# A change to a kernel

A Trainium2 kernel in raw Bass. Each change is traced through the code before it is run; then its result is given, and at the end why.

## The inputs

From the reference program:

~~~python
D_MODEL = 1024
BATCH = 1
SEQ = 128
DEPTH = 2
DEC_BATCH = 1
DEC_SEQ = 1024
PAST_LEN = 128
GRID_W = 64
N_MIXERS = 2
N_HYENA = (DEPTH + 1) // 2
N_SSD = DEPTH // 2
RMS_EPS = 1e-6
HY_SHORT_W = 3
HY_EMB = 33
HY_BANDS = (HY_EMB - 1) // 2
HY_HIDDEN = 64
HY_SHORT_DECAY_FRAC = 0.3
HY_LONG_DECAY_FRAC = 1.5
HY_DECAY_TARGET = 1e-2
HY_MAX_DECAY = math.log(HY_DECAY_TARGET) / HY_SHORT_DECAY_FRAC
HY_MIN_DECAY = math.log(HY_DECAY_TARGET) / HY_LONG_DECAY_FRAC
SSD_D_INNER = 2 * D_MODEL
SSD_HEAD_DIM = 64
SSD_HEADS = SSD_D_INNER // SSD_HEAD_DIM
SSD_GROUPS = 4
SSD_STATE = 128
SSD_CONV_W = 5
SSD_CHUNK = 128
SSD_XBC = SSD_D_INNER + 2 * SSD_GROUPS * SSD_STATE
SSD_IN = SSD_D_INNER + SSD_XBC + 2 * SSD_HEADS
N_EXPERTS = 16
EXPERT_FF = 1024
EC_FACTOR = 2
kernel_name = 'hybrid_hyena_ssd_expert_choice_dit_step'
~~~

The reference program's inputs, by name, type and shape:

~~~text
x_prompt: float32 [1, 128, 1024]
x_sample: float32 [1, 1024, 1024]
state_ssd: float32 [1, 1, 2, 32, 64, 128]
c: float32 [1, 1024]
c_ctx: float32 [1024]
norm_g: float32 [2, 2, 1024]
ada_w: float32 [2, 1024, 6144]
ada_b: float32 [2, 6144]
hy_in_w: float32 [1, 1024, 3072]
hy_in_b: float32 [1, 3072]
hy_short_w: float32 [1, 3, 3072]
hy_short_b: float32 [1, 3072]
hy_f_w1: float32 [1, 33, 64]
hy_f_b1: float32 [1, 64]
hy_f_w2: float32 [1, 64, 64]
hy_f_b2: float32 [1, 64]
hy_f_w3: float32 [1, 64, 2048]
hy_f_freq: float32 [1, 64]
hy_f_bias: float32 [1, 1024]
hy_out_w: float32 [1, 1024, 1024]
ssd_in_w: float32 [1, 1024, 5184]
ssd_conv_w: float32 [1, 5, 3072]
ssd_conv_b: float32 [1, 3072]
ssd_dt_bias: float32 [1, 2, 32]
ssd_A_log: float32 [1, 2, 32]
ssd_D: float32 [1, 32]
ssd_norm_g: float32 [1, 2048]
ssd_out_w: float32 [1, 2048, 1024]
moe_router: float32 [2, 1024, 16]
moe_w_gate: float32 [2, 16, 1024, 1024]
moe_w_up: float32 [2, 16, 1024, 1024]
moe_w_down: float32 [2, 16, 1024, 1024]
final_norm_g: float32 [1024]
~~~

## The kernel

This version passes the check below. Parts that the changes do not touch are left out, as marked.

~~~python
from contextlib import ExitStack
import numpy as np
import concourse.bass as bass
from concourse import mybir
F32 = mybir.dt.float32
F32R = mybir.dt.float32r
U32 = mybir.dt.uint32
ALU = mybir.AluOpType
ACT = mybir.ActivationFunctionType
AX = mybir.AxisListType
P = 128
D = 1024
KD = D // P
TILES = 9
CTX_ROWS = 128
LAT = 1024
TOK = CTX_ROWS + LAT
CTX, LATENT = 0, 1
EPS = 1e-6
HALF = 512
HY_HID = 64
HY_EMB = 33
NFFT = 2 * LAT
HEADS = 32
# ... lines 25 to 33 left out
GAPPED = TOK + 2
# ... lines 35 to 46 left out
class Chain:
    def __init__(self, eng, sem, base=0):
        self.eng, self.sem, self.base, self.n = eng, sem, base, 0
# ... lines 50 to 53 left out
    def link(self, ins):
        self.eng.wait_ge(self.sem, self.step(ins))
class Mem:
    def __init__(self, nc, ctx, prefix=""):
        self.nc, self.ctx, self.prefix, self.sems = nc, ctx, prefix, []
        ctx.callback(self.clear)
# ... lines 60 to 62 left out
    def sb(self, name, shape, dt=F32):
        return self.ctx.enter_context(self.nc.sbuf_tensor(self.prefix + name, shape, dt))
    def psum(self, name="banks"):
        return self.ctx.enter_context(self.nc.psum_tensor(self.prefix + name, [P, 8, HALF], F32))
    def sem(self, name):
        sem = self.nc.alloc_semaphore(name=self.prefix + name)
        self.sems.append(sem)
        return sem
ADA_SLOTS = 4
ADA_K = KD // ADA_SLOTS
FRONT_PIECES = 4
F_ROW = 16
COND_PAD = 32
class Modulation:
    def __init__(self, io, keep, ring, rows, s_in, s_acc):
        self.keep, self.ring, self.rows, self.s_in, self.s_acc = keep, ring, rows, s_in, s_acc
        self.ada = io["ada_w"].rearrange("l (u k p) n -> p l u k n", p=P, u=ADA_SLOTS)
    def load(self, sp, n):
        layer, at = n // 12, n % 12 * HALF
# ... lines 82 to 85 left out
    def product(self, pe, n, out):
        for u in range(ADA_SLOTS):
            pe.wait_ge(self.s_in[u], 16 * (n + 1))
            for k in range(ADA_K):
                for j in range(4):
                    ins = pe.matmul(out[32 * j:32 * j + 32, :], self.keep["cond_t"][:, u * ADA_K + k, :],
                                    self.ring[:, u, k, j * P:(j + 1) * P],
                                    start=(u == 0 and k == 0), stop=(u == ADA_SLOTS - 1 and k == ADA_K - 1))
            ins.then_inc(self.s_acc, 1)
# ... lines 95 to 98 left out
def phase_front(nc, io, keep):
    mod = keep["modulation"]
    rows = mod.rows
    with ExitStack() as ctx:
        m = Mem(nc, ctx, "front_")
        RING = 3
# ... lines 105 to 118 stand in the diff
        s_bias = m.sem("bias_in")
        s_pad = m.sem("cond_padding_zero")
        s_ct = m.sem("cond_transposed")
        s_silu = m.sem("cond_ready")
        s_row = m.sem("piece_in_rows")
# ... lines 124 to 126 left out
        s_done = m.sem("params_kept")
# ... lines 128 to 134 left out
        s_xn = m.sem("scaled")
        s_xt = m.sem("x_transposed")
        s_ea = m.sem("evicted_act")
        s_ed = m.sem("evicted_dve")
# ... lines 139 to 145 stand in the diff
        def args(t, k):
            c = CTX if t == 0 else LATENT
            return keep["gain1"][:, 0, c, k:k + 1], keep["shift1"][:, 0, c, k:k + 1]
        with nc.Block() as block:
            @block.sync
            def _(sp):
                sp.dma_start(cond_rows[0:8, :], io["c_ctx"].rearrange("(k p) -> k p", p=P)).then_inc(s_c, 16)
                sp.dma_start(cond_rows[8:16, :], io["c"][0].rearrange("(k p) -> k p", p=P)).then_inc(s_c, 16)
                filt.load(sp)
                mod.load(sp, 0)
                for n in range(1, FRONT_PIECES):
                    mod.load(sp, n)
                for t in range(TILES):
# ... lines 159 to 161 left out
                    sp.dma_start(xr[:, b, :], src(t)).then_inc(s_x[b], 16)
# ... lines 163 to 170 left out
            def _(pool):
                for n, name in enumerate(("hy_f_b1", "hy_f_b2", "hy_f_freq")):
                    for half in range(2):
                        pool.dma_start(stage[F_ROW + n:F_ROW + n + 1, 3, half * HY_HID:(half + 1) * HY_HID], io[name]
# ... lines 175 to 179 left out
            def _(act):
# ... lines 181 to 190 left out
                    act.wait_ge(s_sq, t + 1)
                    act.activation(st[:, b, 1:2], st[:, b, 0:1], ACT.Sqrt, bias=keep["eps"][:, 0:1], scale=1.0 / D
                                   ).then_inc(s_rt, 1)
                def tile_evict(t):
# ... lines 195 to 210 stand in the diff
                    act.activation(cond_t[:, :, c], pb[:, 0, 8 * c:8 * c + 8], ACT.Silu).then_inc(s_silu, 1)
                act.wait_ge(s_rows0, 1)
                for layer in range(2):
                    for c in range(2):
# ... lines 215 to 221 stand in the diff
                        tile_stats(t + 1)
                    if 1 <= t <= TILES:
# ... lines 224 to 250 stand in the diff
                        pe.wait_ge(s_ea, 4 * (t - 1))
                        pe.wait_ge(s_ed, 4 * (t - 1))
                    for k in range(KD):
                        ins = pe.transpose(pb[:, 2 * (t % 2) + k // 4, (k % 4) * P:(k % 4 + 1) * P],
# ... lines 255 to 257 left out
            def _(dve):
# ... lines 259 to 261 left out
                ch.link(dve.memset(keep["eps"][:, :], EPS))
                dve.memset(st[:, :, :], 0.0).then_inc(s_pad, 1)
                def piece(n):
                    mod.finished(dve, n)
                    dve.tensor_tensor(rows[:, n, :], pb[:, PIECE_BANK[n], 0:P], rows[:, n, :], ALU.add).then_inc(s_row, 1)
                def tile_position(t):
                    b = t % RING
                    if 0 < t < TILES:
                        dve.wait_ge(s_x[b], 16 * (t // RING + 1))
                        dve.wait_ge(s_pos[t % 2], 16 * ((t + 1) // 2))
                        dve.tensor_tensor(xr[:, b, :], xr[:, b, :], pos[:, t % 2, :], ALU.add).then_inc(s_add, 1)
                def tile_scale(t):
# ... lines 274 to 276 left out
                    dve.wait_ge(s_rc, t + 1)
                    if t >= 2:
                        dve.wait_ge(s_xt, t - 1)
# ... lines 280 to 318 stand in the diff
                    if t >= 3:
# ... lines 320 to 325 stand in the diff
    if scale is not None:
        gains = keep["prm"][:, 3, layer * KD + ks.start:layer * KD + ks.stop]
        dve.scalar_tensor_tensor(keep["gain1"][:, layer, c, ks].rearrange("p (n j) -> p n j", j=4), scale, 1.0,
                                 gains.rearrange("p (n j) -> p n j", j=4), ALU.add, ALU.mult).then_inc(s_gain, 1)
def phase_norm(nc, io, keep, layer):
    x_rows = io["x_dram"].rearrange("(t p) d -> t p d", p=P)
    with ExitStack() as ctx:
# ... lines 333 to 337 left out
        hf = m.sb("h", [P, 2, KD, P])
        st = m.sb("stats", [P, 2, 3])
        pb = m.psum()
# ... lines 341 to 348 left out
        s_hi = m.sem("leading_ready")
        s_lo = m.sem("trailing_ready")
        h_hi, h_lo = keep["h_parts"]
# ... lines 352 to 354 left out
        with nc.Block() as block:
# ... lines 356 to 364 left out
            def _(act):
# ... lines 366 to 376 left out
                def tile_evict(t):
                    act.wait_ge(s_tr, t + 1)
                    if t >= 2:
                        act.wait_ge(s_lo, t - 1)
# ... lines 381 to 384 left out
                def tile_lead(t):
                    act.wait_ge(s_ea, 4 * t + 4)
                    act.wait_ge(s_ed, 4 * t + 4)
                    act.activation(h_hi[:, :, t * P:(t + 1) * P], hf[:, t % 2, :, :], ACT.Copy).then_inc(s_hi, 1)
# ... lines 389 to 408 left out
            def _(dve):
# ... lines 410 to 417 left out
                def tile_evict(t):
                    dve.wait_ge(s_tr, t + 1)
                    if t >= 2:
                        dve.wait_ge(s_lo, t - 1)
# ... lines 422 to 425 left out
                def tile_rest(t):
                    dve.wait_ge(s_hi, t + 1)
                    dve.tensor_tensor(h_lo[:, :, t * P:(t + 1) * P], hf[:, t % 2, :, :],
                                      h_hi[:, :, t * P:(t + 1) * P].bitcast(F32), ALU.subtract).then_inc(s_lo, 1)
# ... lines 430 to 438 left out
def hyena_weights(sp, io, keep, q):
    win = io["hy_in_w"][0].rearrange("(k p) (s j c) -> p k s j c", p=P, s=3, c=P)
    sp.dma_start(keep["hy_w"][:, q % 3, :, :], win[:, :, HY_PARTS[q % 3], q // 3, :]).then_inc(keep["s_hy_w"][q % 3], 16)
def phase_hyena_in(nc, io, keep):
    mod = keep["modulation"]
    rows = mod.rows
# ... lines 445 to 460 stand in the diff
        s_mid = m.sem("mid_tap")
        s_cv = m.sem("convolved")
        s_dve = m.sem("dve")
# ... lines 464 to 468 left out
        s_row = m.sem("piece_in_rows")
# ... lines 470 to 473 left out
        prm = keep["prm"]
        x0_dram, u_dram = io["x0_dram"], io["u_dram"]
        LAST_BLOCK = HY_TILES // 3 - 1
        LAST = 2 * 12 - FRONT_PIECES
        FIRST_1 = 12 - FRONT_PIECES
# ... lines 479 to 491 left out
        with nc.Block() as block:
            @block.sync
            def _(sp):
# ... lines 495 to 497 left out
                def vectors(layer):
                    at = 12 * layer
                    sp.wait_ge(s_row, 12 * (layer + 1) - FRONT_PIECES)
# ... lines 501 to 505 left out
                for q in range(HY_TILES):
                    if q + 3 < HY_TILES:
                        sp.wait_ge(s_lo, q + 1)
                        hyena_weights(sp, io, keep, q + 3)
                    if q + 1 < LAST:
                        mod.load(sp, q + 1 + FRONT_PIECES)
# ... lines 512 to 515 left out
                mod.finished(sp, 23)
# ... lines 517 to 519 left out
                store_x0(sp, LAST_BLOCK, keep["s_last_stored"])
                sp.wait_ge(s_ur, HY_TILES)
                store_u(sp, LAST_BLOCK, keep["s_last_stored"])
            @block.tensor
# ... lines 524 to 529 stand in the diff
                    product3(pe, lambda piece: pb[:, bank(q) + piece, 0:THIRD],
                             (split[:, q % 2, 0, :, :], split[:, q % 2, 1, :, :]), lambda w_, k: w_[:, k, :],
                             keep["h_parts"], third).then_inc(s_mm, 1)
                def turn_piece(q):
# ... lines 534 to 558 left out
            def _(act):
                def evict(q):
                    blk, n = q // 3, q % 3
                    if q < LAST:
                        act.wait_ge(s_row, q + 1)
                    else:
                        act.wait_ge(s_mm, q + 1)
# ... lines 566 to 572 left out
                    act.activation(pad[:, pd, THIRD + 3:GAPPED + 1].rearrange("p (a c) -> p a c", c=THIRD),
                                   pb[:, bank(q) + 1:bank(q) + 3, 0:THIRD], ACT.Identity, bias=bias).then_inc(s_ev, 1)
                    act.wait_ge(s_ev, q + 1)
                    act.activation(mid[:, pd, :], pad[:, pd, 1:1 + GAPPED], ACT.Identity,
                                   bias=prm[:, 2, 96 + part * 8 + blk:97 + part * 8 + blk],
                                   scale=prm[:, 2, 24 + part * 8 + blk:25 + part * 8 + blk]).then_inc(s_mid, 1)
                def lead(q):
                    act.wait_ge(keep["s_hy_w"][q % 3], 16 * (q // 3 + 1))
                    if q >= 2:
                        act.wait_ge(s_lo, q - 1)
                        act.wait_ge(s_mm, q - 1)
                    act.activation(split[:, q % 2, 0, :, :], w[:, q % 3, :, :], ACT.Copy).then_inc(s_hi, 1)
                def evict_u(blk, gos):
                    b = blk % 2
                    for go in gos:
                        tiles = ((0, 4), (4, 8), (8, 9))[go]
                        act.wait_ge(s_tr, 3 * blk + go + 1)
                        if go == 0 and blk >= 2:
                            act.wait_ge(s_us[b], 16 * (blk // 2))
# ... lines 592 to 604 stand in the diff
                        evict_u(q // 3 - 1, (2,))
                evict_u(HY_TILES // 3 - 1, (2,))
            @block.vector
            def _(dve):
                def rest(q):
                    dve.wait_ge(s_hi, q + 1)
                    dve.tensor_tensor(split[:, q % 2, 1, :, :], w[:, q % 3, :, :],
                                      split[:, q % 2, 0, :, :].bitcast(F32), ALU.subtract).then_inc(s_lo, 1)
                def piece(q):
                    n = q + FRONT_PIECES
                    mod.finished(dve, n)
                    turned = turned_piece(q)
                    if turned is not None:
                        ks = slice(4 * (turned % 2), 4 * (turned % 2) + 4)
                        cols = turned_out(q).rearrange("p (n j w) -> p n j w", n=1, j=4)
                        for c in range(2):
                            modulation_columns(dve, keep, 1, c, ks, cols[:, :, :, c] if turned < 2 else None,
                                               cols[:, :, :, c] if turned >= 2 else None, s_gain)
                    dve.tensor_tensor(rows[:, n, :], piece_out(q), rows[:, n, :], ALU.add).then_inc(s_row, 1)
                def a_rows(layer):
                    if layer == 0:
                        dve.wait_ge(s_gin, 64)
                    dve.wait_ge(s_row, 12 * layer + 10 - FRONT_PIECES)
# ... lines 628 to 640 stand in the diff
                    if q < LAST:
                        piece(q)
                    for layer in range(2):
                        if q == 12 * layer + 10 - FRONT_PIECES:
                            a_rows(layer)
                    dve.wait_ge(s_mid, q + 1)
                    first = prm[:, 2, part * 8 + blk:part * 8 + blk + 1]
                    last = prm[:, 2, 48 + part * 8 + blk:49 + part * 8 + blk]
                    ch.link(dve.scalar_tensor_tensor(mid[:, pd, :], pad[:, pd, 0:GAPPED], first, mid[:, pd, :],
# ... lines 650 to 652 left out
                    dve.scalar_tensor_tensor(out[:, n, :], pad[:, pd, 2:2 + GAPPED], last, mid[:, pd, :],
# ... lines 654 to 659 left out
                    if q + 2 < HY_TILES:
                        rest(q + 2)
# ... lines 662 to 671 left out
TAPS = 2 * LAT + 2 * CTX_ROWS
TAP_TILES = TAPS // P
FOLD = TAPS // 2
ROUND = 1.5 * 2.0 ** 23
TWO_PI_HI = 6.28125
TWO_PI_LO = float(2 * np.pi - 6.28125)
PI_IN = 3.1415925
# ... lines 679 to 699 stand in the diff
        eng.dma_start(self.w1[:, :], io["hy_f_w1"][0]).then_inc(s_in, 16)
        for half in range(2):
            at = slice(half * HY_HID, (half + 1) * HY_HID)
            eng.dma_start(self.w2[at, :], io["hy_f_w2"][0]).then_inc(s_in, 16)
    def products(self, pe, pb, layer):
        pe.wait_ge(self.s_in, 64)
        if layer:
            pe.wait_ge(self.s_sin, 1)
        for n in range(self.PIECES):
            for half in range(2):
                at = slice(half * HY_HID, (half + 1) * HY_HID)
                cols = n * self.WIDTH
                if layer:
# ... lines 713 to 733 stand in the diff
        ch.link(dve.scalar_tensor_tensor(arg[:, :], turns[:, :], -TWO_PI_HI, arg[:, :], ALU.mult, ALU.add))
        ch.link(dve.scalar_tensor_tensor(arg[:, :], turns[:, :], -TWO_PI_LO, arg[:, :], ALU.mult, ALU.add))
        dve.tensor_scalar(arg[:, :], arg[:, :], PI_IN, -PI_IN, ALU.min, ALU.max).then_inc(self.s_arg, 1)
SQ = float(np.sqrt(0.5))
# ... lines 738 to 750 left out
CONV_TILES = (("transforms", [P, FWD_SIZE]), ("window", [P, 2, HALF]), ("u", [P, TILES, HALF]),
# ... lines 752 to 758 left out
    at = slice(h * HALF, (h + 1) * HALF)
# ... lines 760 to 769 left out
def phase_long_conv(nc, io, keep):
    with ExitStack() as ctx:
        m = Mem(nc, ctx, "conv_")
        with ExitStack() as rounded:
            rates, win_r, ut_r, taps_r, z_r, kf_ctx_r = [
                rounded.enter_context(nc.sbuf_tensor("conv_rounded_" + name, shape, F32R)) for name, shape in CONV_TILES]
# ... lines 776 to 793 left out
        pb = m.psum()
# ... lines 795 to 817 left out
        filt = keep["filt"]
# ... lines 819 to 825 left out
        with nc.Block() as block:
# ... lines 827 to 857 left out
            def _(pe):
# ... lines 859 to 866 left out
                def transform(order, leading, trailing, ctx_parts, ready, counter, free, h):
                    for at, blk in enumerate(order):
# ... lines 869 to 871 left out
                        for part in (RE, IM):
# ... lines 873 to 876 left out
                            else:
                                group, half = 2 + (blk - 2) // 2, blk % 2
                                own, other = (0, 1) if part == RE else (1, 0)
                                for which, table in ((own, 0), (other, 1 + part)):
                                    src = 2 * (group - 1) + which
# ... lines 882 to 943 left out
            def _(act):
                act.wait_ge(s_negt, 16)
                with act.Fori(0, 2) as h:
                    act.wait_ge(s_half, h * 64 + 64)
                    for n in range(TAP_TILES):
# ... lines 949 to 952 left out
                        if n == 5:
                            act.activation(kf_ctx_r[:, :, :], taps[:, 16:18, :], ACT.Copy).then_inc(s_zh, 1)
                    def lead_filter(n):
                        act.wait_ge(s_zk, h * 8 + (n + 1))
                        act.activation(kf_r[:, n, :, :], z[:, n, :, :], ACT.Copy).then_inc(s_zh, 1)
                    def keep_filter(at):
                        act.wait_ge(s_kd, h * BLOCKS + (at + (2 if ORDER[at] in (2, 4, 6) else 1)))
                        act.activation(kf(ORDER[at]), pb[:, 2 * (at % 3):2 * (at % 3) + 2, :], ACT.Copy).then_inc(s_ke, 1)
                    def lead_input(i):
                        n = INPUT_SUMS[i]
                        act.wait_ge(s_zu, h * 8 + (i + 1))
                        act.activation(lead_in[n], ut[:, 7:9, :] if n == 3 else z[:, n, :, :], ACT.Copy).then_inc(s_zh, 1)
# ... lines 965 to 967 left out
                    keep_filter(0)
                    lead_filter(2)
                    lead_filter(3)
                    keep_filter(1)
                    keep_filter(2)
                    lead_filter(4)
                    lead_filter(5)
                    keep_filter(3)
# ... lines 976 to 984 stand in the diff
                    keep_filter(7)
                    keep_filter(8)
                    for i in range(6, 8):
                        lead_input(i)
                    for ct in range(CT_HALF):
# ... lines 990 to 993 left out
                        act.activation(v[:, 0:3 * HALF].rearrange("p (a c) -> p a c", c=HALF),
                                       pb[:, 3 * (ct % 2):3 * (ct % 2) + 3, :], ACT.Copy)
                        act.activation(v[:, 3 * HALF:4 * HALF], pb[:, 6, :], ACT.Copy).then_inc(s_ve, 1)
            @block.vector
            def _(dve):
                tt_ = dve.tensor_tensor
                with dve.Fori(0, 2) as h:
# ... lines 1001 to 1011 left out
                    def rest(out, src, lead, ready):
                        dve.wait_ge(s_zh, h * 18 + ready)
                        tt_(out, src, lead.bitcast(F32), ALU.subtract).then_inc(s_zl, 1)
# ... lines 1015 to 1038 left out
                    tt_(zz(1), a, b, ALU.subtract).then_inc(s_zk, 1)
                    rest_filter(0)
                    rest_filter(1)
                    tt_(zz(2), zz(4), zz(6), ALU.subtract).then_inc(s_zk, 1)
                    tt_(zz(3), zz(7), zz(5), ALU.subtract).then_inc(s_zk, 1)
# ... lines 1044 to 1054 left out
                    stt(zz(5), q(4), -SQ, q(2), ALU.mult, ALU.subtract).then_inc(s_zk, 1)
# ... lines 1056 to 1072 left out
                    tt_(zz(2), x(0), x(2), ALU.subtract).then_inc(s_zu, 1)
                    tt_(x(3), x(3), x(1), ALU.subtract).then_inc(s_zu, 1)
                    tt_(zz(0), a, b, ALU.add).then_inc(s_zu, 1)
                    tt_(zz(1), a, b, ALU.subtract).then_inc(s_zu, 1)
# ... lines 1077 to 1081 left out
                    stt(zz(5), b, -SQ, x(2), ALU.mult, ALU.subtract).then_inc(s_zu, 1)
# ... lines 1083 to 1111 left out
                    for ct in range(CT_HALF):
                        v = vs[ct % 2]
                        dve.wait_ge(s_ve, h * CT_HALF + (ct + 1))
                        def piece(n, k=1):
                            return v[:, n * 256:(n + k) * 256]
# ... lines 1117 to 1152 left out
class Router:
    COLS = 32
    BATCHES = ((0, 5), (5, TILES))
    def __init__(self, m, io, keep, layer, pb, turn_bank, part_bank, small_bank):
        self.io, self.keep, self.layer = io, keep, layer
        self.turned = pb[:, turn_bank:turn_bank + 2, :]
        self.part = pb[:, part_bank, 0:P]
        self.logit = pb[:, small_bank, 0:EXPERTS]
        self.aff_t = pb[0:EXPERTS, small_bank, :]
        self.h_rows = io["h_dram"].rearrange("(t p) d -> t p d", p=P)
        self.hr = m.sb("h_rows", [P, 2, D])
        self.ht = m.sb("h_turned", [P, KD, P])
        self.vec = m.sb("vec", [P, 2, 2, D])
        self.wr = m.sb("router", [P, KD, self.COLS])
        self.adder = m.sb("adder", [P, EXPERTS])
        self.parts = m.sb("parts", [P, P])
        self.st = m.sb("stats", [P, 2, 3])
        self.top = m.sb("top", [P, 3, TILES])
        self.lg = m.sb("logits", [P, TILES, EXPERTS])
        self.ex = m.sb("ex", [P, TILES, EXPERTS])
        self.junk = m.sb("junk", [P, D])
        self.s_wr = m.sem("router_in")
        self.s_pad = m.sem("router_padded")
        self.s_add = m.sem("adder_ready")
        self.s_vec = m.sem("vectors_in")
        self.s_sq = m.sem("squared")
        self.s_rt = m.sem("root")
        self.s_dve = m.sem("router_dve")
        self.s_h = m.sem("h_ready")
        self.s_hs = [m.sem(f"h_stored{b}") for b in range(2)]
        self.s_tr = m.sem("h_transposed")
        self.s_ht = m.sem("ht_ready")
        self.s_pt = m.sem("partial_logits")
        self.s_pk = m.sem("parts_kept")
        self.s_lg = m.sem("logits")
        self.s_lk = m.sem("logits_kept")
        self.s_sh = m.sem("logits_less_max")
        self.s_ex = m.sem("exp_ready")
        self.s_af = m.sem("affinities")
        self.s_at = m.sem("affinity_transposed")
        self.s_ct = m.sem("affinity_kept")
    def load(self, sp):
        io, layer = self.io, self.layer
# ... lines 1196 to 1217 left out
    def keep_turned(self, act, t):
# ... lines 1219 to 1221 left out
        act.activation(self.ht[:, :, :].rearrange("p (a k) c -> p a (k c)", a=2), self.turned, ACT.Copy).then_inc(self.s_ht, 1)
    def keep_parts(self, act, t):
# ... lines 1224 to 1226 left out
        act.activation(self.parts[:, :], self.part, ACT.Copy).then_inc(self.s_pk, 1)
# ... lines 1228 to 1289 left out
    def shift(self, dve, ch, n):
# ... lines 1291 to 1293 left out
        dve.tensor_tensor(self.lg[:, a:b, :], self.lg[:, a:b, :], self.top[:, 0, a:b].unsqueeze(2).broadcast_to([P, b - a, EXPERTS]),
                          ALU.subtract).then_inc(self.s_sh, 1)
# ... lines 1296 to 1306 left out
def phase_hyena_out(nc, io, keep):
    x_rows = io["x_dram"].rearrange("(t p) d -> t p d", p=P)
    with ExitStack() as ctx:
# ... lines 1310 to 1319 left out
        pb = m.psum()
# ... lines 1321 to 1326 left out
        s_hi = m.sem("leading_ready")
        s_lo = m.sem("trailing_ready")
        s_x = [m.sem(f"x_in{b}") for b in range(3)]
        s_mm = m.sem("projected")
# ... lines 1331 to 1341 left out
        with nc.Block() as block:
            @block.sync
            def _(sp):
                def load_g(t):
                    if t >= G_RING:
                        sp.wait_ge(s_lo, lead_count(t - G_RING))
# ... lines 1348 to 1374 left out
            def _(act):
                def lead(t):
                    act.wait_ge(s_g[t % G_RING], 16 * (t // G_RING + 1))
                    if t >= 2:
                        act.wait_ge(s_mm, t - 1)
                        act.wait_ge(s_lo, lead_count(t - 2))
                    act.activation(g_parts[:, t % 2, 0, :, :], g[:, t % G_RING, :, :], ACT.Copy).then_inc(s_hi, 1)
                for half in range(2):
                    act.wait_ge(s_w[half], 16)
                    for piece in range(W_PIECES):
                        ks, cols = weight_piece(half, piece)
                        act.activation(w_parts[:, 0, ks, cols], w[:, ks, cols], ACT.Copy).then_inc(s_hi, 1)
# ... lines 1387 to 1412 left out
            def _(pe):
                def project(t, half):
                    if half == 0:
                        pe.wait_ge(s_lo, lead_count(t))
# ... lines 1417 to 1443 left out
            def _(dve):
# ... lines 1445 to 1451 left out
                def rest(t):
                    dve.wait_ge(s_hi, lead_count(t))
                    dve.tensor_tensor(g_parts[:, t % 2, 1, :, :], g[:, t % G_RING, :, :],
                                      g_parts[:, t % 2, 0, :, :].bitcast(F32), ALU.subtract).then_inc(s_lo, 1)
# ... lines 1456 to 1496 left out
PIECES = 6
# ... lines 1498 to 1501 left out
class Choice:
    def __init__(self, m, keep, pb):
        SEG = 64 + EXPERTS
        self.keep, self.pb = keep, pb
        self.vals = m.sb("vals", [SEG, CAP_LAT])
        self.idx = m.sb("idx", [SEG, CAP_LAT], U32)
        self.idxf = m.sb("idxf", [SEG, CAP_LAT])
        self.late = m.sb("late_half", [EXPERTS, 2, CAP_LAT])
        self.early = m.sb("early_wins", [EXPERTS, CAP_LAT])
        self.ctx_top = m.sb("ctx_top", [EXPERTS, 2, CAP_CTX])
        self.four = m.sb("ctx_slots_four_times", [EXPERTS, 2, 4, 32])
        self.s_top = m.sem("slots_chosen")
        self.s_it = m.sem("slots_transposed")
    def turn(self, pe):
        pb, keep, vals, idxf, four = self.pb, self.keep, self.vals, self.idxf, self.four
# ... lines 1517 to 1523 left out
    def choose(self, dve, ch):
        SEG = 64 + EXPERTS
        cur, vals, idx, idxf = self.keep["cur"], self.vals, self.idx, self.idxf
        late, early, ctx_top, four = self.late, self.early, self.ctx_top, self.four
# ... lines 1528 to 1550 left out
        keep, pb = self.keep, self.pb
# ... lines 1552 to 1564 left out
        pb = m.psum()
# ... lines 1566 to 1602 left out
        pb = m.psum()
# ... lines 1604 to 1799 left out
def phase_experts(nc, io, keep, layer):
    with ExitStack() as ctx:
# ... lines 1802 to 1814 left out
        pb = m.psum()
# ... lines 1816 to 1826 left out
        s_wh = m.sem("down_leading")
        s_wl = m.sem("down_trailing")
# ... lines 1829 to 1834 left out
        with nc.Block() as block:
# ... lines 1836 to 1875 left out
            def _(pe):
# ... lines 1877 to 1885 left out
                with pe.Fori(0, EXPERTS) as e:
                    pe.wait_ge(s_xt, e * 3 + 3)
                    for f in range(KD):
                        half, col = f // 4, (f % 4) * P
# ... lines 1890 to 1921 left out
            def _(act):
# ... lines 1923 to 1930 left out
                def lead(e, half, part):
                    if part == 0:
                        act.wait_ge(s_ring[4 + half], e * 16 + 16)
                    ks = slice(4 * part, 4 * part + 4)
                    act.activation(wd[:, half, 0, ks, :], ring[:, 4 + half, ks, :], ACT.Copy).then_inc(s_wh, 1)
# ... lines 1936 to 1952 left out
            def _(dve):
                def rest(e, half, part):
                    dve.wait_ge(s_wh, e * 4 + (2 * half + part + 1))
                    ks = slice(4 * part, 4 * part + 4)
                    dve.tensor_tensor(wd[:, half, 1, ks, :], ring[:, 4 + half, ks, :], wd[:, half, 0, ks, :].bitcast(F32),
                                      ALU.subtract).then_inc(s_wl, 1)
# ... lines 1959 to 2027 left out
    at = z_tile_of(q) * P if x is None else INNER + x * P
# ... lines 2029 to 2043 left out
GH = HEADS // GROUPS
# ... lines 2045 to 2051 left out
def phase_ssd_in(nc, io, keep):
    with ExitStack() as ctx:
        m = Mem(nc, ctx, "ssdin_")
        w, wdt, hcol = keep["ssd_w"], keep["ssd_wdt"], keep["ssd_hcol"]
        split = m.sb("w_split", [P, 2, 2, KD, P], F32R)
# ... lines 2057 to 2067 left out
        pb = m.psum()
        s_w, s_wdt = keep["s_ssd_w"], keep["s_ssd_wdt"]
        s_hi = m.sem("w_leading")
        s_lo = m.sem("w_trailing")
        s_dts = m.sem("dt_weights_split")
        s_mm = m.sem("projected")
# ... lines 2074 to 2095 left out
        prm, rates, tri, ident = keep["prm"], keep["rates"], keep["tri"], keep["ident"]
# ... lines 2097 to 2121 left out
        def columns(c):
# ... lines 2123 to 2132 left out
        with nc.Block() as block:
# ... lines 2134 to 2313 left out
            def _(act):
                ch = Chain(act, s_act)
                def lead(q):
                    if q >= TILES_IN:
                        return
                    act.wait_ge(s_w[q % SSD_RING], 16 * (q // SSD_RING + 1))
                    if q >= 2:
                        act.wait_ge(s_lo, q - 1)
                        act.wait_ge(s_mm, q - 1)
                    act.activation(split[:, q % 2, 0, :, :], w[:, q % SSD_RING, :, :], ACT.Copy).then_inc(s_hi, 1)
# ... lines 2324 to 2451 left out
            def _(dve):
                ch = Chain(dve, s_dve)
                def rest(q):
                    if q >= TILES_IN:
                        return
                    dve.wait_ge(s_hi, q + 1)
                    dve.tensor_tensor(split[:, q % 2, 1, :, :], w[:, q % SSD_RING, :, :], split[:, q % 2, 0, :, :].bitcast(F32),
                                      ALU.subtract).then_inc(s_lo, 1)
# ... lines 2460 to 2575 left out
            def _(pool):
                for q in range(TILES_IN):
                    x, s_done = xbc_tile_of(q), s_st[q % 2]
                    if x is None:
                        pool.wait_ge(s_ev, q + 1)
                        pool.dma_start(io["z_dram"][:, :, z_tile_of(q), :].rearrange("t p c -> p t c"),
                                       out[:, q % 2, 0:TOK].rearrange("p (t c) -> p t c", c=P)).then_inc(s_done, 16)
                    else:
                        pool.wait_ge(s_si, XBC_BEFORE[q] + 1)
                        group, at = (x // 4, x % 4) if x < Z_TILES else (x % 4, 4 + (x - Z_TILES) // 4)
                        pool.dma_start(io["xbc_dram"][0, :, group, at, :], out[:, q % 2, 0:P]).then_inc(s_done, 16)
                        pool.dma_start(io["xbc_dram"][1:, :, group, at, :].rearrange("t p c -> p t c"),
                                       out[:, q % 2, LAT_AT:].rearrange("p (t c) -> p t c", c=P)).then_inc(s_done, 16)
# ... lines 2589 to 2596 left out
def phase_scan(nc, io, keep):
# ... lines 2598 to 2600 left out
    with ExitStack() as ctx:
# ... lines 2602 to 2620 left out
        pb = m.psum()
# ... lines 2622 to 2650 left out
        rates, ident, tri, prm = keep["rates"], keep["ident"], keep["tri"], keep["prm"]
# ... lines 2652 to 2659 left out
        with nc.Block() as block:
            @block.sync
            def _(sp):
                def load(n):
# ... lines 2664 to 2666 left out
                    src = bass.AP(io["row_dram"].tensor, (t * 2 * HEADS + g * GH) * P, [[0, P], [HEADS * P, 2], [1, GH * P]])
                    sp.dma_start(cum[:, r, :, :, :].rearrange("p d h l -> p d (h l)"), src).then_inc(s_cum[r], 16)
# ... lines 2669 to 2752 left out
            def _(act):
# ... lines 2754 to 2758 left out
                def decays(n):
# ... lines 2760 to 2763 left out
                    for h in range(GH):
                        col = g * GH + h
# ... lines 2766 to 2794 left out
            def _(dve):
                def exponents(n):
# ... lines 2797 to 2800 left out
                    for h in range(GH):
                        col = HEADS + g * GH + h
# ... lines 2803 to 2928 left out
def build(nc, io):
    with ExitStack() as ctx:
        m = Mem(nc, ctx)
        tri = m.sb("tri", [P, 5, P])
        keep = {
# ... lines 2934 to 2937 left out
            "prm": m.sb("prm", [P, 4, 120]),
# ... lines 2939 to 2941 left out
            "s_const": ctx.enter_context(nc.semaphore("const_in")),
# ... lines 2943 to 2957 left out
        hyena = ctx.enter_context(ExitStack())
        early = Mem(nc, hyena, "hyena_")
        with nc.sbuf_tensor("hyena_rounded_work", [P, KD * D], F32R) as rounded:
            keep["hyena_work_r"] = rounded
        keep["hyena_work"] = early.sb("work", [P, KD * D])
        keep["hyout_w"] = keep["hyena_work"][:, :].rearrange("p (k n) -> p k n", k=KD)
        keep["s_g_stored"] = early.sem("g_stored")
        keep["s_hyout_w"] = [early.sem(f"hyout_w_in{half}") for half in range(2)]
        until_conv = ctx.enter_context(ExitStack())
        early = Mem(nc, until_conv, "early_")
        keep["filt"] = early.sb("filt", [P, FOLD])
        keep["negt"] = early.sb("negt", [P, TAP_TILES])
        ring = early.sb("ring", [P, ADA_SLOTS, ADA_K, HALF])
        keep["s_last_stored"] = early.sem("last_block_stored")
        keep["s_negt"], keep["s_conv_half"] = early.sem("times_in"), early.sem("filter_half_in")
        rows8 = ring[:, :, :, :].rearrange("p a b c -> p (a b) c")
        keep["conv_early"] = (rows8[:, 0, :], rows8[:, 1, :], rows8[0:1, 3, :], rows8[:, 4:8, :])
        with ExitStack() as inner:
            early = Mem(nc, inner, "hyin_early_")
            keep["modulation"] = Modulation(io, keep, ring, early.sb("mod_rows", [P, 24, P]),
# ... lines 2978 to 2983 stand in the diff
            phase_hyena_in(nc, io, keep)
        phase_long_conv(nc, io, keep)
        until_conv.close()
# ... lines 2987 to 2989 left out
        with ExitStack() as ssd:
            keep["rates"] = ssd.enter_context(nc.sbuf_tensor("rates", [P, TILES, 5, 2 * HEADS], F32))
            with ExitStack() as inner:
                keep["h_parts"] = [inner.enter_context(nc.sbuf_tensor(f"h1_{part}", [P, KD, TOK], F32R))
                                   for part in ("leading", "trailing")]
                early = Mem(nc, inner, "ssd_")
                keep["ssd_w"] = early.sb("w", [P, SSD_RING, KD, P])
                keep["ssd_wdt"] = early.sb("wdt", [P, KD, 2 * HEADS])
                keep["ssd_hcol"] = early.sb("head_columns", [2 * HEADS, 3])
                keep["s_ssd_w"] = [early.sem(f"w_in{b}") for b in range(SSD_RING)]
                keep["s_ssd_wdt"] = early.sem("dt_weights_in")
# ... lines 3001 to 3005 left out
def shape_constants():
# ... lines 3007 to 3014 left out
    def clock(n):
        at = np.concatenate([np.arange(n), n - np.arange(n)])
        at[n] = 0
# ... lines 3018 to 3069 left out
    io = {n[3:]: nc.dram_tensor(n, a.shape, F32, kind="ExternalInput").ap() for n, a in arrays.items()}
# ... lines 3071 to 3077 left out
    arrays, io = lay_out(nc, inputs)
# ... lines 3079 to 3081 left out
~~~

## The check

Each version is built for the chip and then run in the instruction-level simulator with its race detector on. The run must end, and the outputs must be finite and agree with the reference within bounds. A version can fail by a data race, a semaphore race, a deadlock, NaN or inf, wrong values, a read of memory that it has not written, or a refusal by the build. The simulator fills memory that was never written with NaN and refuses most reads of bytes that still belong to an earlier tile.

## Change 1, to the kernel above

~~~diff
--- before.py
+++ after.py
@@ -105,14 +105,18 @@
         cond_rows = m.sb("cond_rows", [16, P])
         cond_t = keep["cond_t"]
         stage = m.sb("stage", [P, 4, P])
-        filt = Filter(m, io, keep["filt"], keep["prm"])
+        filt = keep["filter_net"]
+        filt.weights(m)
+        HF = 3
+        w, split = keep["hy_w"], keep["hy_split"]
+        s_wh, s_wl = keep["s_hy_lead"], keep["s_hy_rest"]
         d_all = m.sb("d_all", [P, 1, HEADS])
         s_d = m.sem("d_in")
         work = keep["hyena_work"][:, :].rearrange("p (n d) -> p n d", d=D)
         xr, pos, xn, junk = work[:, 0:RING, :], work[:, 3:5, :], work[:, 5:7, :], work[:, 7, :]
-        hf = m.sb("h", [P, 2, KD, P])
+        hf = m.sb("h", [P, HF, KD, P])
         st = m.sb("stats", [P, 2, 3])
-        pb = m.psum()
+        pb = keep["first_banks"]
         s_c = m.sem("cond_in")
         s_stage = m.sem("stage_in")
         s_rows0 = m.sem("rows_zero")
@@ -139,7 +143,7 @@
         s_hi = m.sem("leading_ready")
         s_lo = m.sem("trailing_ready")
         h_hi, h_lo = keep["h_parts"]
-        PIECE_BANK = (3, 4, 5, 6)
+        PIECE_BANK = (3, 4, 3, 4)
         PARAM_BANK, MOD_BANK = 7, 4
         def src(t):
             return io["x_prompt"][0] if t == 0 else io["x_sample"][0, (t - 1) * P:t * P, :]
@@ -195,16 +199,18 @@
                     act.wait_ge(s_xt, t + 1)
                     if t == 0:
                         act.wait_ge(s_gain, 4)
-                    if t >= 2:
-                        act.wait_ge(s_lo, t - 1)
+                    if t >= HF:
+                        act.wait_ge(s_lo, t - HF + 1)
                     for k in range(0, 4):
                         gain, shift = args(t, k)
-                        act.activation(hf[:, t % 2, k, :], pb[:, 2 * (t % 2) + k // 4, (k % 4) * P:(k % 4 + 1) * P],
+                        act.activation(hf[:, t % HF, k, :], pb[:, 2 * (t % 2) + k // 4, (k % 4) * P:(k % 4 + 1) * P],
                                        ACT.Identity, bias=shift, scale=gain).then_inc(s_ea, 1)
                 def tile_lead(t):
+                    if t == 0:
+                        act.wait_ge(filt.s_mm, 2)
                     act.wait_ge(s_ea, 4 * t + 4)
                     act.wait_ge(s_ed, 4 * t + 4)
-                    act.activation(h_hi[:, :, t * P:(t + 1) * P], hf[:, t % 2, :, :], ACT.Copy).then_inc(s_hi, 1)
+                    act.activation(h_hi[:, :, t * P:(t + 1) * P], hf[:, t % HF, :, :], ACT.Copy).then_inc(s_hi, 1)
                 act.wait_ge(s_ct, 1)
                 act.wait_ge(s_pad, 2)
                 for c in range(2):
@@ -215,7 +221,6 @@
                         act.dma_start(rows[c::32, layer * 12:layer * 12 + 12, :], row_blocks(io["ada_b"][layer])
                                       ).then_inc(s_bias, 16)
                 filt.sine(act, 0)
-                filt.sine(act, 1)
                 tile_stats(0)
                 for t in range(TILES + 2):
                     if t + 1 < TILES:
@@ -224,27 +229,33 @@
                         tile_evict(t - 1)
                     if t >= 2:
                         tile_lead(t - 2)
+                    if t == TILES:
+                        for q in range(2):
+                            act.wait_ge(keep["s_hy_w"][q], 16)
+                            act.activation(split[:, q, 0, :, :], w[:, q, :, :], ACT.Copy).then_inc(s_wh, 1)
             @block.tensor
             def _(pe):
                 pe.wait_ge(keep["s_const"], 16)
                 pe.wait_ge(s_c, 32)
                 pe.transpose(pb[:, 0, 0:16], cond_rows[:, :], keep["ident"][0:16, 0:16]).then_inc(s_ct, 1)
+                pe.wait_ge(s_silu, 2)
+                mod.product(pe, 0, pb[:, PIECE_BANK[0], 0:P])
                 pe.wait_ge(s_stage, 16 * (len(keep["param_rows"]) + 6))
                 for n, cnt in enumerate(keep["param_counts"]):
                     pe.transpose(pb[:, PARAM_BANK, n * P:n * P + cnt], stage[0:cnt, n, :],
                                  keep["ident"][0:cnt, 0:cnt]).then_inc(s_tr, 1)
-                pe.wait_ge(s_silu, 2)
+                mod.product(pe, 1, pb[:, PIECE_BANK[1], 0:P])
                 filt.products(pe, pb, 0)
-                mod.product(pe, 0, pb[:, PIECE_BANK[0], 0:P])
-                mod.product(pe, 1, pb[:, PIECE_BANK[1], 0:P])
-                filt.products(pe, pb, 1)
-                mod.product(pe, 2, pb[:, PIECE_BANK[2], 0:P])
-                mod.product(pe, 3, pb[:, PIECE_BANK[3], 0:P])
+                for n in range(2, FRONT_PIECES):
+                    pe.wait_ge(s_row, n - 1)
+                    mod.product(pe, n, pb[:, PIECE_BANK[n], 0:P])
                 pe.wait_ge(s_row, FRONT_PIECES)
                 for n in range(FRONT_PIECES):
                     ins = pe.transpose(pb[:, MOD_BANK, n * P:(n + 1) * P], rows[:, n, :], keep["ident"][:, :])
                 ins.then_inc(s_mt, 1)
-                pe.wait_ge(filt.s_arg, 2)
+                pe.wait_ge(s_done, 4)
+                filt.products(pe, pb, 1)
+                pe.wait_ge(filt.s_arg, 1)
                 for t in range(TILES):
                     pe.wait_ge(s_xn, t + 1)
                     if t >= 2:
@@ -280,39 +291,37 @@
                     dve.tensor_scalar(xn[:, b, :], xr[:, t % RING, :], st[:, b, 2:3], None, ALU.mult).then_inc(s_xn, 1)
                 def tile_evict(t):
                     dve.wait_ge(s_xt, t + 1)
-                    if t >= 2:
-                        dve.wait_ge(s_lo, t - 1)
+                    if t >= HF:
+                        dve.wait_ge(s_lo, t - HF + 1)
                     for k in range(4, KD):
                         gain, shift = args(t, k)
-                        dve.tensor_scalar(hf[:, t % 2, k, :], pb[:, 2 * (t % 2) + k // 4, (k % 4) * P:(k % 4 + 1) * P],
+                        dve.tensor_scalar(hf[:, t % HF, k, :], pb[:, 2 * (t % 2) + k // 4, (k % 4) * P:(k % 4 + 1) * P],
                                           gain, shift, ALU.mult, ALU.add).then_inc(s_ed, 1)
                 def tile_rest(t):
                     dve.wait_ge(s_hi, t + 1)
-                    dve.tensor_tensor(h_lo[:, :, t * P:(t + 1) * P], hf[:, t % 2, :, :],
+                    dve.tensor_tensor(h_lo[:, :, t * P:(t + 1) * P], hf[:, t % HF, :, :],
                                       h_hi[:, :, t * P:(t + 1) * P].bitcast(F32), ALU.subtract).then_inc(s_lo, 1)
+                dve.wait_ge(s_bias, 64)
+                piece(0)
                 dve.wait_ge(s_tr, 4)
                 for n, cnt in enumerate(keep["param_counts"]):
                     dve.tensor_copy(keep["prm"][:, n, 0:cnt], pb[:, PARAM_BANK, n * P:n * P + cnt]).then_inc(s_done, 1)
                 dve.wait_ge(s_done, 4)
+                piece(1)
                 filt.angles(dve, pb, 0)
+                piece(2)
+                piece(3)
                 dve.wait_ge(s_d, 16)
                 for h in range(2):
                     dve.tensor_copy(keep["d_skip"][h * HEAD:(h + 1) * HEAD, :], d_all[h * HEAD:(h + 1) * HEAD, 0, h::2])
-                dve.wait_ge(s_bias, 64)
-                piece(0)
-                piece(1)
-                filt.angles(dve, pb, 1)
-                piece(2)
-                piece(3)
+                tile_position(1)
                 dve.wait_ge(s_mt, 1)
                 turned = pb[:, MOD_BANK, :].rearrange("p (n j w) -> p n j w", n=FRONT_PIECES, j=4)
                 for c in range(2):
                     modulation_columns(dve, keep, 0, c, slice(0, KD), turned[:, 0:2, :, c], turned[:, 2:4, :, c], s_gain)
                 dve.wait_ge(s_gain, 4)
                 for t in range(TILES + 3):
-                    if t == 0:
-                        tile_position(1)
-                    else:
+                    if t:
                         tile_position(t + 1)
                     if t < TILES:
                         tile_scale(t)
@@ -320,6 +329,11 @@
                         tile_rest(t - 3)
                     if 1 <= t <= TILES:
                         tile_evict(t - 1)
+                    if t == TILES:
+                        for q in range(2):
+                            dve.wait_ge(s_wh, q + 1)
+                            dve.tensor_tensor(split[:, q, 1, :, :], w[:, q, :, :], split[:, q, 0, :, :].bitcast(F32),
+                                              ALU.subtract).then_inc(s_wl, 1)
 def modulation_columns(dve, keep, layer, c, ks, shift, scale, s_gain):
     if shift is not None:
         dve.tensor_copy(keep["shift1"][:, layer, c, ks].rearrange("p (n j) -> p n j", j=4), shift).then_inc(s_gain, 1)
@@ -445,16 +459,16 @@
     with ExitStack() as ctx:
         m = Mem(nc, ctx, "hyin_")
         w = keep["hy_w"]
-        split = m.sb("w_split", [P, 2, 2, KD, P], F32R)
+        split = keep["hy_split"]
+        filt = keep["filter_net"]
         pad = m.sb("pad", [P, 2, GAPPED + 2])
         mid = m.sb("mid", [P, 2, GAPPED])
         work = keep["hyena_work"]
         out = work[:, 0:3 * GAPPED].rearrange("p (n c) -> p n c", n=3)
         u = work[:, 3 * GAPPED:5 * GAPPED].rearrange("p (n c) -> p n c", n=2)
         u_rows = work[:, 5 * GAPPED:5 * GAPPED + 2 * TOK].rearrange("p (b t c) -> p b t c", b=2, c=P)
-        pb = m.psum()
-        s_hi = m.sem("w_leading")
-        s_lo = m.sem("w_trailing")
+        pb = keep["first_banks"]
+        s_hi, s_lo = keep["s_hy_lead"], keep["s_hy_rest"]
         s_mm = m.sem("projected")
         s_zero = m.sem("pads_zero")
         s_ev = m.sem("padded")
@@ -524,6 +538,8 @@
             def _(pe):
                 def project(q):
                     pe.wait_ge(s_lo, q + 1)
+                    if q == 1:
+                        pe.wait_ge(filt.s_arg, 2)
                     if q >= 2:
                         pe.wait_ge(s_ev, q - 1)
                         pe.wait_ge(s_row, min(q - 1, LAST))
@@ -592,13 +608,13 @@
                         act.activation(u_rows[:, b, tiles[0]:tiles[1], :],
                                        pb[:, 6 + go % 2, 0:(tiles[1] - tiles[0]) * P].rearrange("p (a c) -> p a c", c=P),
                                        ACT.Copy).then_inc(s_ur, 1)
-                lead(0)
-                lead(1)
                 act.wait_ge(s_zero, 6)
                 for q in range(HY_TILES):
                     evict(q)
                     if q + 2 < HY_TILES:
                         lead(q + 2)
+                    if q == 1:
+                        filt.sine(act, 1)
                     if q % 3 == 2:
                         evict_u(q // 3, (0, 1))
                     if q and q % 3 == 0:
@@ -628,13 +644,12 @@
                     at = slice(12 * layer + 8, 12 * layer + 10)
                     dve.scalar_tensor_tensor(rows[:, at, :], rows[:, at, :], 1.0, rows[:, 2 * layer:2 * layer + 2, :],
                                              ALU.add, ALU.mult).then_inc(s_ar, 2)
-                rest(0)
-                rest(1)
                 for b in range(2):
                     for at in (0, CTX_ROWS + 1, GAPPED + 1):
                         w_ = 2 if at == CTX_ROWS + 1 else 1
                         dve.memset(pad[:, b, at:at + w_], 0.0).then_inc(s_zero, 1)
                 ch = Chain(dve, s_dve)
+                filt.angles(dve, pb, 1)
                 for q in range(HY_TILES):
                     blk, n = q // 3, q % 3
                     part, pd = HY_PARTS[n], q % 2
@@ -679,21 +694,23 @@
 class Filter:
     PIECES = 3
     WIDTH = FOLD // PIECES
-    def __init__(self, m, io, filt, prm):
-        self.io, self.filt = io, filt
+    BANK = (0, 5)
+    def __init__(self, nc, m, io, filt, prm, columns, later):
+        self.io, self.filt, self.col = io, filt, columns
         self.bias, self.freq = [prm[:, 3, F_ROW + n:F_ROW + n + 1] for n in range(2)], prm[:, 3, F_ROW + 2:F_ROW + 3]
-        self.z = m.sb("tap_clock", [HY_EMB, TAPS])
-        self.w1 = m.sb("f_w1", [HY_EMB, HY_HID])
-        self.w2 = m.sb("f_w2", [P, HY_HID])
-        self.col = m.sb("f_columns", [P, 2])
-        self.arg = m.sb("angle", [P, FOLD])
-        self.turns = m.sb("turns", [P, FOLD])
-        self.h1 = self.turns
+        with ExitStack() as until_lead:
+            self.z, arg, turns = [until_lead.enter_context(nc.sbuf_tensor("filter_" + name, shape, F32)) for name, shape in
+                                  (("clock", [HY_EMB, TAPS]), ("angle", [P, FOLD]), ("turns", [P, FOLD]))]
+        self.arg, self.turns = (arg, later[:, 0:FOLD]), (turns, later[:, FOLD:2 * FOLD])
+        self.h1 = turns
         self.s_in = m.sem("filter_in")
         self.s_mm = m.sem("filter_layer")
         self.s_dve = m.sem("filter_dve")
         self.s_arg = m.sem("angle_ready")
         self.s_sin = m.sem("sine_ready")
+    def weights(self, m):
+        self.w1 = m.sb("f_w1", [HY_EMB, HY_HID])
+        self.w2 = m.sb("f_w2", [P, HY_HID])
     def load(self, eng):
         io, s_in = self.io, self.s_in
         eng.dma_start(self.z[:, :], io["zfeat"]).then_inc(s_in, 16)
@@ -713,21 +730,21 @@
                     w, src = self.w2[at, :], self.h1[at, cols:cols + self.WIDTH]
                 else:
                     w, src = self.w1[:, :], self.z[:, half * FOLD + cols:half * FOLD + cols + self.WIDTH]
-                ins = pe.matmul(pb[at, n, 0:self.WIDTH], w, src, start=True, stop=True)
+                ins = pe.matmul(pb[at, self.BANK[layer] + n, 0:self.WIDTH], w, src, start=True, stop=True)
         ins.then_inc(self.s_mm, 1)
     def sine(self, act, layer):
         act.wait_ge(self.s_arg, layer + 1)
-        act.activation((self.h1, self.filt)[layer][:, :], self.arg[:, :], ACT.Sin).then_inc(self.s_sin, 1)
+        act.activation((self.h1, self.filt)[layer][:, :], self.arg[layer][:, :], ACT.Sin).then_inc(self.s_sin, 1)
     def angles(self, dve, pb, layer):
         ch = Chain(dve, self.s_dve, layer * 7)
-        arg, turns, col = self.arg, self.turns, self.col
+        arg, turns, col = self.arg[layer], self.turns[layer], self.col
         if layer == 0:
             for n in range(2):
                 ch.link(dve.tensor_tensor(col[:, n:n + 1], self.bias[n], self.freq, ALU.mult))
         else:
             dve.wait_ge(self.s_sin, 1)
         dve.wait_ge(self.s_mm, layer + 1)
-        ch.link(dve.tensor_scalar(arg[:, :].rearrange("p (a c) -> p a c", c=self.WIDTH), pb[:, 0:self.PIECES, 0:self.WIDTH],
+        ch.link(dve.tensor_scalar(arg[:, :].rearrange("p (a c) -> p a c", c=self.WIDTH), pb[:, self.BANK[layer]:self.BANK[layer] + self.PIECES, 0:self.WIDTH],
                                   self.freq, col[:, layer:1 + layer], ALU.mult, ALU.add))
         ch.link(dve.tensor_scalar(turns[:, :], arg[:, :], 1 / (2 * np.pi), ROUND, ALU.mult, ALU.add))
         ch.link(dve.tensor_scalar(turns[:, :], turns[:, :], ROUND, None, ALU.subtract))
@@ -976,9 +993,9 @@
                     keep_filter(4)
                     lead_filter(6)
                     lead_filter(7)
-                    keep_filter(5)
                     act.wait_ge(s_u, h * 16 + 16)
                     act.activation(win_r[:, 0, :], ut[:, 0, :], ACT.Copy).then_inc(s_zh, 1)
+                    keep_filter(5)
                     keep_filter(6)
                     for i in range(6):
                         lead_input(i)
@@ -2978,6 +2995,12 @@
                                             [early.sem(f"ada_in{u}") for u in range(ADA_SLOTS)], early.sem("ada_summed"))
             keep["hy_w"] = early.sb("hyena_w", [P, 3, KD, P])
             keep["s_hy_w"] = [early.sem(f"hyena_w_in{b}") for b in range(3)]
+            keep["hy_split"] = early.sb("w_split", [P, 2, 2, KD, P], F32R)
+            keep["s_hy_lead"], keep["s_hy_rest"] = early.sem("w_leading"), early.sem("w_trailing")
+            later = keep["hyena_work"][:, 5 * GAPPED:5 * GAPPED + 2 * FOLD]
+            keep["first_banks"] = early.psum()
+            columns = early.sb("filter_columns", [P, 2])
+            keep["filter_net"] = Filter(nc, early, io, keep["filt"], keep["prm"], columns, later)
             keep["h_parts"] = [inner.enter_context(nc.sbuf_tensor(f"h0_{part}", [P, KD, TOK], F32R))
                                for part in ("leading", "trailing")]
             phase_front(nc, io, keep)
~~~

### Trace

1. The hunks, in order.
- H1: `Filter` now comes from `keep["filter_net"]`; `HF = 3`; `hf` grows to three slots; `pb` is the shared `first_banks`.
- H2: `PIECE_BANK` becomes (3, 4, 3, 4).
- H3: ACT `tile_evict` uses `t % HF` and `s_lo`; `tile_lead(0)` waits `filt.s_mm >= 2`.
- H4: `filt.sine(act, 1)` leaves the front.
- H5: ACT makes `split[:, q, 0]` for q = 0, 1 (`s_wh`). PE is reordered; layer 1 products follow `s_mt` and `s_done >= 4`; `s_arg` wait is 1.
- H6: DVE is reordered; `angles(1)` leaves; `tile_position(1)` moves up.
- H7: DVE makes `split[:, q, 1]` (`s_wl`).
- H8 to H11: `phase_hyena_in` shares `split`, `pb`, `s_hi`, `s_lo`; `project(1)` waits `s_arg >= 2`; `lead(0..1)` and `rest(0..1)` go; `sine(1)` and `angles(1)` arrive.
- H12, H13: `BANK = (0, 5)`; `z`, `arg`, `turns` are freed at once; layer 1 uses `later`.
- H14: `keep_filter(5)` moves behind the `win_r` copy.
- H15: the new allocations in `build`.

2. Aliases. FOLD = 2304/2 = 1152, WIDTH = 384. `z` takes 9216 B, `arg` and `turns` 4608 B each: 18432 B. They are freed, and `h0_leading` (8 × 1152 × 4 = 36864 B) is allocated next, so it covers all three. Is `h_hi` written while they are live? Its first write is `tile_lead(0)`, behind `act.wait_ge(filt.s_mm, 2)`. `s_mm` = 2 sits on the last layer 1 matmul; matmuls complete in program order, so every PE read of `z` and `h1` is finished. Layer 1 waits `s_sin >= 1`, so the ACT read of `arg[0]` is finished too. `h_lo` lies past byte 36864. No alias is read under its old name afterwards.

3. Banks 0 to 2, layer 0. `filt.products(pe, pb, 0)` overwrites bank 0, read by the Silu; `pe.wait_ge(s_silu, 2)` precedes it. DVE reads banks 0 to 2 in `angles(0)`; the tile transposes into banks 0 to 3 wait `s_arg >= 1`, raised at the end of that chain. Closed.

4. Banks 3 and 4. Piece 0 goes to bank 3, piece 1 to bank 4. n = 2 waits `s_row >= 1` (piece 0 has read bank 3), n = 3 waits `s_row >= 2`. The transposes into `MOD_BANK` 4 wait `s_row >= 4`. Tile 1 writes bank 3 after that. Each reuse has its wait.

5. Banks 5 to 7, layer 1. Bank 7 is `PARAM_BANK`; `pe.wait_ge(s_done, 4)` covers the four copies out of it. Bank 4 is read by `modulation_columns` meanwhile, a different bank. Nothing printed in the front writes 5 to 7 later.

6. Front deadlock. PE: product 0, transposes (`s_tr`), product 1, layer 0, products 2 and 3. DVE: piece 0, copies, piece 1, `angles(0)`, pieces 2 and 3. Each DVE wait is met by a PE step needing only earlier DVE steps. `s_bias` comes from ACT DMAs issued before `sine(0)`. PE layer 1 needs `s_sin`, which ACT raises before any tile work. `tile_position(1)` waits on DMAs only. No cycle.

7. `hf` ring. t = 3 writes slot 0 and waits `s_lo >= 1`, that is `tile_rest(0)`. t = 8 writes slot 2 and waits `s_lo >= 6`, that is `tile_rest(5)`. On DVE trip t, `tile_rest(t - 3)` precedes `tile_evict(t - 1)`, so the count needed is already due. Correct.

8. Early split. ACT at t = 9 waits `s_hy_w[q] >= 16` for q = 0, 1. The front loads of `hy_w` are in left-out lines. DVE waits `s_wh >= q + 1`. In the next phase `lead(2)` waits `s_lo >= 1`, `rest(2)` waits `s_hi >= 3`, `project(0)` waits `s_lo >= 1`. The semaphores belong to `early`, so the counts carry over and match. The removed `lead(0..1)` and `rest(0..1)` take only waits that reappear in the front.

9. Banks 5 to 7 across the phase. `angles(dve, pb, 1)` reads them at the start of `phase_hyena_in`. `project(1)` waits `s_arg >= 2`, which shields everything behind it on PE. Ahead of it stand `project(0)` and possibly the product of piece 4 and `turn_piece`. `bank(q)`, `piece_out(q)` and the PE loop order are left out. `evict_u` reads banks 6 and 7, whose transposes need block 0's `u`, produced on DVE after `angles(1)`. The printed lines show no unguarded writer.

10. `later`. GAPPED = 1154, so `later` is `work[:, 5770:8074]`, exactly `u_rows` (2 × TOK = 2304 = 2 × FOLD). In the front these bytes are `xn` and `junk`, finished at the block's end. `angles(1)` writes `arg[1]` = 5770..6922 and `turns[1]` = 6922..8074, that is `u_rows[:, 0]` and `u_rows[:, 1]`. Its first instruction writes `arg` before any read; `col` was written in the front.

11. Is the Sin read of `arg[1]` ordered before ACT's own write of `u_rows[:, 0]`? `sine(1)` runs at q = 1 after `lead(3)` and raises `s_sin`. `evict_u(0, (0, 1))` comes at q = 2 and waits only `s_tr >= 1` and then `s_tr >= 2`. Nothing printed waits `s_sin >= 2`. The indirect path: ACT then runs `evict(2)`, whose `s_ev` increment it waits on with `act.wait_ge(s_ev, q + 1)`. The Trainium skill, "PSUM — Partial Sum Buffer", gives the ScalarE queue as strict FIFO, and an increment on an engine instruction fires on completion. So the wait on `s_ev >= 3` is a wait for a later ACT instruction than the Sin, standing before the overwrite. That orders them. `turns[1]` is last read before `s_arg` = 2, long before block 1.

12. Chains on DVE. `angles(1)` uses base 7 on `filter_dve`: layer 0 links 2 + 5 = 7 steps, matching the passing constant, and the semaphore now outlives the front. Its wait `s_sin >= 1` and `s_mm >= 2` are already met. Neighbours are the `pad` memsets and `piece(0)`, on other bytes. `sine(1)` waits `s_arg >= 2`, which DVE raises before its loop, so no cycle.

13. `keep["filt"]` is now written in `phase_hyena_in` and read in `phase_long_conv`, a later block.

14. H14. The `s_zh` increments keep their order, since `keep_filter` raises `s_ke` only. The `win_r` copy now precedes `keep_filter(5)`. Does it overwrite something still in use? It waits `s_u` as before but loses `keep_filter(5)`'s wait on `s_kd`, which implied PE progress through the transforms. `win_r` aliases the window, read by lines that are left out; `lead_filter(7)` just ahead waits `s_zk >= 8h + 8`, after all taps were windowed and summed. Whether the `s_u` load depends on `s_ke` is in left-out lines.

15. Space. `split` (16 KiB) is now live in the front and `hf` adds 4 KiB, while 18 KiB of filter tiles leave it: about 2 KiB net. PSUM holds one tensor of eight banks until `inner` closes.

16. Weighing. No printed line gives a certain fault. The riskiest accesses are the layer 1 results left in banks 5 to 7, closed by `pe.wait_ge(filt.s_arg, 2)`, and the overwrite of `arg[1]` by `u_rows`, closed by `act.wait_ge(s_ev, q + 1)`. A data race there is the possible failure; the forecast is a pass.

Verdict before the run: it passes the check (chance of passing: 62 in 100).

### Result

The version passed the check. It also gave the right result on a Trainium2 chip.

## Why change 1 passed

A near version read memory that it had not written, or went out of bounds:

~~~text
RuntimeError: Attempt to read data for psum tensor hyin_banks (id: 2) accessed memory that's potentially conflicting with
  - front_banks (line 66, 
~~~

From that version to this one:

~~~diff
--- before.py
+++ after.py
@@ -117,5 +117,5 @@
         hf = m.sb("h", [P, HF, KD, P])
         st = m.sb("stats", [P, 2, 3])
-        pb = m.psum()
+        pb = keep["first_banks"]
         s_c = m.sem("cond_in")
         s_stage = m.sem("stage_in")
@@ -468,5 +468,5 @@
         u = work[:, 3 * GAPPED:5 * GAPPED].rearrange("p (n c) -> p n c", n=2)
         u_rows = work[:, 5 * GAPPED:5 * GAPPED + 2 * TOK].rearrange("p (b t c) -> p b t c", b=2, c=P)
-        pb = m.psum()
+        pb = keep["first_banks"]
         s_hi, s_lo = keep["s_hy_lead"], keep["s_hy_rest"]
         s_mm = m.sem("projected")
@@ -2999,4 +2999,5 @@
             keep["s_hy_lead"], keep["s_hy_rest"] = early.sem("w_leading"), early.sem("w_trailing")
             later = keep["hyena_work"][:, 5 * GAPPED:5 * GAPPED + 2 * FOLD]
+            keep["first_banks"] = early.psum()
             columns = early.sb("filter_columns", [P, 2])
             keep["filter_net"] = Filter(nc, early, io, keep["filt"], keep["prm"], columns, later)
~~~

The delicate place is data that crosses a phase boundary in PSUM. `filt.products(pe, pb, 1)` runs in `phase_front` and leaves the layer 1 results in banks 5, 6 and 7 (`BANK = (0, 5)`, `PIECES = 3`). Their reader, `filt.angles(dve, pb, 1)`, now runs in `phase_hyena_in`.

It holds because both phases take `pb = keep["first_banks"]`, allocated once by `keep["first_banks"] = early.psum()` and alive until `inner` closes. Writer and reader name one tensor.

The near version kept `pb = m.psum()` in each phase. The matmuls wrote `front_banks`, and the next phase read the same addresses as `hyin_banks`. The message names both tensors: a read of `hyin_banks` "potentially conflicting with" `front_banks`. It names no instruction; likely it is the first `tensor_scalar` of `angles(dve, pb, 1)`. The rule is the one the check states: most reads of bytes that still belong to an earlier tile are refused.

Both tensors are `[P, 8, HALF]`, all of PSUM, so on a chip the near version would likely have found the values in place (not run).

Ownership alone does not keep the values: `pe.wait_ge(filt.s_arg, 2)` in `project(1)` holds later PE writes until `angles(1)` has read those banks.

The trace in hindsight. Steps 5 and 9 decided it, by following banks 5 to 7 across the phase to `pe.wait_ge(filt.s_arg, 2)`. The shared `first_banks` was listed in step 1 and step 15 but never tested as the thing that makes that read legal, which is where the near version broke.

Steps 8, 9 and 14 rested on left-out lines: the `hy_w` loads, `bank(q)` and `piece_out(q)`, the `s_u` load. Step 2 assumed that `h0_leading` lands on the freed filter tiles. The clean run with the race detector settles, for the simulator, steps 9, 11 and 14; the chip run gave the right result.

To carry over. When a change moves the reader of a PSUM result into a later phase than its matmul, check that both phases use one PSUM tensor allocated outside them, and that a wait holds the new phase's matmuls off those banks until the read is done.
